# A change to a kernel

A Trainium2 kernel in raw Bass. Each change is traced through the code before it is run; then its result is given, and at the end why.

## The inputs

From the reference program:

~~~python
D_MODEL = 1024
BATCH = 1
SEQ = 512
DEPTH = 2
DEC_BATCH = 1
DEC_SEQ = 32
PAST_LEN = 256
CHUNK = 64
D_MIX = D_MODEL
A_HEADS = 4
A_DV = (D_MIX // 2) // A_HEADS
A_DK = A_DV // 2
A_RANK = 16
A_TAU = 16.0
A_QK = A_HEADS * A_DK
A_VW = A_HEADS * A_DV
B_HEADS = 8
B_HD = (D_MIX // 2) // B_HEADS
B_W = B_HEADS * B_HD
B_LEFT_CHUNKS = 8
B_LEFT = B_LEFT_CHUNKS * CHUNK
REL_CLIP = 128
SPLITS = (A_QK, A_QK, A_VW, A_RANK, A_VW, B_W, B_W, B_W)
N_IN = A_QK + A_QK + A_VW + A_RANK + A_VW + B_W + B_W + B_W
D_FF = 2816
EPS = 1e-6
kernel_name = "hybrid_gla_chunkband_streaming_step"
_drawn_inputs = setup_inputs
def setup_inputs(seed: int = 0) -> dict:
    key = jax.random.key(seed)
    ks = jax.random.split(key, 24)
    nrm = lambda k, shape, scale: jax.random.normal(k, shape, jnp.float32) * scale
    W = min(B_LEFT, PAST_LEN)
    return {
        "x_prompt": nrm(ks[0], (BATCH, SEQ, D_MODEL), 1.0),
        "x_sample": nrm(ks[1], (DEC_BATCH, DEC_SEQ, D_MODEL), 1.0),
        "state_gla": nrm(ks[2], (DEPTH, DEC_BATCH, A_HEADS, A_DK, A_DV), 1.0),
        "cache_k": nrm(ks[3], (DEPTH, DEC_BATCH, W, B_HEADS, B_HD), 1.0),
        "cache_v": nrm(ks[4], (DEPTH, DEC_BATCH, W, B_HEADS, B_HD), 1.0),
        "norm_ffn1": 1.0 + nrm(ks[5], (DEPTH, D_MODEL), 0.02),
        "w_ffn1_gate": nrm(ks[6], (DEPTH, D_MODEL, D_FF), D_MODEL ** -0.5),
        "w_ffn1_up": nrm(ks[7], (DEPTH, D_MODEL, D_FF), D_MODEL ** -0.5),
        "w_ffn1_down": nrm(ks[8], (DEPTH, D_FF, D_MODEL), D_FF ** -0.5),
        "norm_mix": 1.0 + nrm(ks[9], (DEPTH, D_MODEL), 0.02),
        "w_in": nrm(ks[10], (DEPTH, D_MODEL, N_IN), D_MODEL ** -0.5),
        "w_alpha": nrm(ks[11], (DEPTH, A_RANK, A_QK), A_RANK ** -0.5),
        "b_alpha": nrm(ks[12], (DEPTH, A_QK), 0.1),
        "gla_norm": 1.0 + nrm(ks[13], (DEPTH, A_DV), 0.02),
        "attn_bias": nrm(ks[14], (DEPTH, B_HEADS, 2 * REL_CLIP + 1), 0.5),
        "attn_norm": 1.0 + nrm(ks[15], (DEPTH, B_HD), 0.02),
        "w_out": nrm(ks[16], (DEPTH, D_MIX, D_MODEL), D_MIX ** -0.5),
        "norm_ffn2": 1.0 + nrm(ks[17], (DEPTH, D_MODEL), 0.02),
        "w_ffn2_gate": nrm(ks[18], (DEPTH, D_MODEL, D_FF), D_MODEL ** -0.5),
        "w_ffn2_up": nrm(ks[19], (DEPTH, D_MODEL, D_FF), D_MODEL ** -0.5),
        "w_ffn2_down": nrm(ks[20], (DEPTH, D_FF, D_MODEL), D_FF ** -0.5),
        "final_norm": 1.0 + nrm(ks[21], (D_MODEL,), 0.02),
    }
def setup_inputs(seed=0):
    import zlib
    import numpy as np
    out = dict(_drawn_inputs(seed))
    spreads = {}
    factors = {'norm_ffn1': 3.46,
     'gla_norm': 18.368,
     'attn_norm': 11.804,
     'norm_ffn2': 6.444,
     'final_norm': 7.512}
    for name, (base, spread) in spreads.items():
        noise = np.random.default_rng([zlib.crc32(name.encode()), seed]).standard_normal(out[name].shape)
        drawn = base * np.exp(spread * noise) if base else spread * noise
        out[name] = __import__('jax').numpy.asarray(drawn.astype(out[name].dtype))
    for name, factor in factors.items():
        out[name] = (out[name] * factor).astype(out[name].dtype)
    return out
~~~

## The kernel

This version passes the check below. Parts that the changes do not touch are left out, as marked.

~~~python
from contextlib import ExitStack
import concourse.bass as bass
from concourse import mybir
from concourse.alu_op_type import AluOpType as ALU
f32 = mybir.dt.float32
f32r = mybir.dt.float32r
i32 = mybir.dt.int32
ACT = mybir.ActivationFunctionType
AX = mybir.AxisListType
P = 128
DEPTH = 2
D_MODEL = 1024
D_FF = 2816
SEQ, DEC = 512, 32
T = SEQ + DEC
HALF = T // 2
KT = D_MODEL // P
FT = D_FF // P
FINAL_DVE = KT - 2
GROUPS = [(0, 3), (3, 7), (7, 11)]
BLOCKS = FT
SUB = 4 * P
CH = 64
A_HEADS, A_DK, A_DV, RANK = 4, 64, 128, 16
B_HEADS, HD = 8, 64
# ... lines 26 to 28 left out
BAND = 512
EXT = BAND + P
# ... lines 31 to 40 left out
SIDE_UNITS = [("v", j) for j in range(4)] + [(c, j) for j in range(4) for c in "qk"] + [("r", j) for j in range(4)]
# ... lines 42 to 47 left out
def schedule():
# ... lines 49 to 61 left out
    at[(15, 4)] = [("MERGE", 0)]
    at[(15, 5)] = [("MERGE", 1)]
# ... lines 64 to 69 stand in the diff
EVENS_FIRST = [0, 2, 4, 6, 1, 3, 5, 7]
X_SUMS = DOWN_UNITS + KT + DOWN_UNITS
PRODUCTS = ["a11", "a12", "s1", "s2", "s4", "s3", "a22"]
BANK = {"a11": "A", "a12": "B", "s1": "C", "s2": "A", "s4": "C", "s3": "A", "a22": "D"}
TAKEN = ["a11", "s1", "s2", "a22"]
IN_ORDER = [(p, kk) for p in PRODUCTS for kk in range(4)]
FIRST_ORDER = ([(p, kk) for p in ("a11", "a12", "s1") for kk in range(3)] + [(p, 3) for p in ("a11", "a12", "s1")] + [("s2", kk) for kk in range(3)] + [("a22", kk) for kk in range(3)]
# ... lines 77 to 80 left out
    layer, no = divmod(f, 2)
# ... lines 82 to 84 left out
def x_sum(norm, pos):
    layer, n = divmod(norm - 1, 3)
    return layer * X_SUMS + (DOWN_UNITS - KT, DOWN_UNITS, X_SUMS - KT)[n] + pos + 1
# ... lines 88 to 100 left out
VECTORS = {"g1": (DEPTH + 1) * KT, "gm": DEPTH * KT, "g2": DEPTH * KT, "ggla": DEPTH, "gatt": DEPTH, "balpha": 2 * DEPTH}
# ... lines 102 to 113 left out
def encoder_step(nc, xT, bias_rev, vectors,
# ... lines 115 to 117 left out
    with ctx:
        def sb(name, shape, dt=f32, scope=ctx):
            return scope.enter_context(nc.sbuf_tensor(name, shape, dt))
        def sem(name):
            return ctx.enter_context(nc.semaphore(name))
# ... lines 123 to 128 left out
        S = sb("S", [P, T])
        sq_acc = sb("sq_acc", [P, T])
        sq_tmp = sb("sq_tmp", [P, T])
        tmp = sb("tmp", [P, 2, T])
        sil = sb("sil", [P, T])
        ones = sb("ones", [P, P])
        ident = sb("ident", [P, P])
        vec = sb("vec", [P, sum(VECTORS.values())])
        first = {name: sum(list(VECTORS.values())[:n]) for n, name in enumerate(VECTORS)}
        g1, gm, g2, ggla, gatt, balpha = (vec[:, first[name]:first[name] + VECTORS[name]] for name in VECTORS)
        eps = sb("eps", [P, 1])
# ... lines 140 to 148 left out
        with ExitStack() as ffn_scope:
# ... lines 150 to 152 left out
            hl = sb("hl", [P, KT, T], f32r, ffn_scope)
# ... lines 154 to 159 left out
            raw_y = [sb(f"raw_y{s}", [P, 2, SUB], f32, ffn_scope) for s in range(2)]
# ... lines 161 to 167 left out
        bkT = sb("bkT", [P, 4, NKEY])
# ... lines 169 to 188 left out
        first_squares = [ev[:, 1, n, :] for n in range(2)] + [tk[:, 1, n, :, :].rearrange("p a b -> p (a b)") for n in range(2)]
# ... lines 190 to 193 left out
        px = [ctx.enter_context(nc.psum_tensor(f"px{s}", [P, 2, 512], f32)) for s in range(2)]
        skew = nc.dram_tensor("skew", [DEPTH, B_HEADS, P, BAND], f32, kind="Internal").ap()
        ext_dram = nc.dram_tensor("ext_dram", [DEPTH * B_HEADS, EXT], f32, kind="Internal").ap()
        def bank(n):
            return px[(n % 4) // 2][:, n % 2, :]
        def pair(s, side=None):
            return (side or pu)[s][:, :, 0:HALF]
        def sides(f, g):
            return (px, pu) if (g + (f == 2)) % 2 == 0 else (pu, px)
        def block_banks(b):
            f, i = b // BLOCKS, b % BLOCKS // 2
# ... lines 205 to 211 stand in the diff
            return half[:, 0:4, :].rearrange("p a (b t) -> p (a b) t", b=2)
        def combined(z):
            return z[:, :, :].rearrange("p (c k) (b t) -> p c (k b) t", c=4, b=2)
        def two(row):
            return row.rearrange("p (a b) -> p a b", a=2)
        x_loaded = [sem(f"x_loaded{k}") for k in range(KT)]
        sq_made = sem("sq_made")
# ... lines 219 to 221 left out
        skew_stored = sem("skew_stored")
# ... lines 223 to 231 left out
        sq_step = sem("sq_step")
        stats_done = sem("stats_done")
        rms_ready = sem("rms_ready")
        S_ready = sem("S_ready")
        silu_ready = sem("silu_ready")
        y_loaded = [sem(f"y_loaded{s}") for s in range(2)]
# ... lines 238 to 250 left out
        x_summed = sem("x_summed")
        z_staged = sem("z_staged")
        z_part, z_made = sem("z_part"), sem("z_made")
        zb_hi, zb_lo, zt_hi, zt_lo = sem("zb_hi"), sem("zb_lo"), sem("zt_hi"), sem("zt_lo")
        mix_loaded = sem("mix_loaded")
        gla_in = sem("gla_in")
        bias_loaded = [sem(f"bias_loaded{j}") for j in range(B_HEADS // 2)]
# ... lines 258 to 299 left out
        pool_ready = Signal(sem("pool_ready"), ["states", "scores", "zero_oB"] + [("bias", j) for j in range(4)])
# ... lines 301 to 328 left out
        def _(sp):
            x_rows = xT.rearrange("(k p) t -> p k t", p=P)
            sp.dma_start(ext[:, EXT - 2 * REL - 1:EXT], bias_rev).then_inc(ext_loaded, 16)
# ... lines 332 to 340 stand in the diff
                    kind, old = RAW_ORDER[n - 2]
                    if kind == "block":
                        sp.wait_ge(x_lo, old + 1)
                        sp.wait_ge(v_made, old + 1)
                    else:
                        sp.wait_ge(lo_ready, old + 3)
                return raw[n % 2], raw_loaded[n % 2]
            def load(U, columns, src):
                buf, loaded = raw_left(("unit", U))
                rows = RANK if columns == 2 * P else P
                sp.dma_start(buf[0:rows, 0:columns], src).then_inc(loaded, 16)
            def block_loads(b, w):
                buf, loaded = raw_left(("block", b))
                sp.dma_start(buf[:, :], w[0]).then_inc(loaded, 16)
            def side_loads(b, w):
# ... lines 356 to 362 stand in the diff
            def ffn_loads(f, gate_up, down):
                layer = f // 2
                for g, (i0, i1) in enumerate(GROUPS):
                    for i in range(i0, i1):
                        for mat in range(2):
                            if f + i + mat:
                                block_loads(f * BLOCKS + 2 * i + mat, gate_up[layer, i, mat])
# ... lines 370 to 396 left out
            for m in [*range(FINAL_DVE), *range(FINAL_DVE, KT)]:
                sp.wait_ge(*((y_ready, m + 1) if m < FINAL_DVE else (y_ready_pool, m + 1 - FINAL_DVE)))
                sp.dma_start(yT[m * P:(m + 1) * P, :], x[:, m, :]).then_inc(y_stored, 16)
            sp.wait_ge(y_stored, 16 * KT)
            sp.wait_ge(outs, OUTS * DEPTH)
        @block.gpsimd
        def _(pool):
            pool.memset(ones[:, :], 1.0).then_inc(const_made, 1)
            pool.memset(ident[:, :], 0.0).then_inc(const_made, 1)
            pool.memset(eps[:, :], EPS).then_inc(const_made, 1)
# ... lines 407 to 411 left out
            pool.affine_select(out=ident[:, :], in_=ident[:, :], compare_op=ALU.not_equal, fill=1.0,
                               base=0, pattern=[[-1, P]], channel_multiplier=1).then_inc(const_made, 1)
            pool.memset(restart[:, 0:T:CH], 0.0).then_inc(const_made, 1)
            pool.affine_select(out=causal[:, :, :], in_=causal[:, :, :], compare_op=ALU.is_ge, fill=0.0,
# ... lines 416 to 427 stand in the diff
                    pool.wait_ge(sq_step, base + 2 * n - 1)
                    pool.tensor_tensor(sq_tmp[:, :], x[:, m, :], x[:, m, :], ALU.mult).then_inc(sq_step, 1)
                    pool.wait_ge(sq_step, base + 2 * n)
                    pool.tensor_tensor(sq_acc[:, :], sq_acc[:, :], sq_tmp[:, :], ALU.add).then_inc(sq_step, 1)
            def sums(b, gate_up):
                layer, i, mat = b // (2 * BLOCKS), b % BLOCKS // 2, b % 2
# ... lines 434 to 458 stand in the diff
                pool.memset(st[:, :, 0, :], 0.0).then_inc(*pool_ready.of("states"))
                pool.memset(atm[:, :, :, :, :], 0.0).then_inc(*pool_ready.of("scores"))
                wait_for(pool, act_free, layer, ("O", NTT - 1, 1))
                wait_for(pool, state_made, layer, (NTT - 1, 0, 1))
# ... lines 463 to 469 stand in the diff
                    if j == 0:
                        pool.dma_start(cv[:, :, :], values[layer].rearrange("(c p) d -> p c d", p=P)).then_inc(cv_loaded, 16)
                pool.memset(oB[:, NTT - 1, :], 0.0).then_inc(*pool_ready.of("zero_oB"))
                for j in range(4):
                    pool.wait_ge(bias_loaded[j], 16 * layer + 16)
                    pool.memset(bt[0:CH, 2 * j:2 * j + 2, BAND - CH:BAND], NEG * HD ** 0.5)\
                        .then_inc(*pool_ready.of(("bias", j)))
# ... lines 477 to 487 left out
                for j in range(4):
# ... lines 489 to 492 left out
                    wait_for(pool, summed, layer, ("B",) + ITEMS[PAIR_ITEMS * (j + 1) - 1])
# ... lines 494 to 509 stand in the diff
                pool.wait_ge(gained, m + 1 - FINAL_DVE)
                pool.wait_ge(S_ready, 3 * DEPTH + 1)
                pool.tensor_tensor(x[:, m, :], x[:, m, :], S[:, :], ALU.mult).then_inc(y_ready_pool, 1)
        @block.tensor
        def _(pe):
            pe.sem_inc(unit_done, 2)
            def k_products(slot, k, hi, lo, first, last, out=None):
                if out is None:
                    out = pu[slot]
                for n, (w, z) in enumerate(((unit_hi, hi), (unit_hi, lo), (unit_lo, hi))):
                    for a in range(2):
                        mm = pe.matmul(out[:, a, 0:HALF], w[slot][:, k * P:(k + 1) * P],
# ... lines 522 to 524 left out
            def products(U, slot, k_tiles, hi, lo, before_k=None, order=None, freed=None, out=None):
                pe.wait_ge(lo_ready, U + 3)
                pe.wait_ge(evacuated, U + 1)
                for n, k in enumerate(order or range(k_tiles)):
                    if before_k is not None:
                        before_k(n)
                    mm = k_products(slot, k, hi, lo, n == 0, n == k_tiles - 1, out)
                    if freed and n < k_tiles - 1:
                        mm.then_inc(*z_free.of((freed, k)))
# ... lines 534 to 546 stand in the diff
                def before_k(k):
                    pe.wait_ge(z_ready, norm // 3 * KT + (k + 1))
                    if k == KT - 2:
                        pe.wait_ge(evacuated, U + 1)
                        stats(norm)
                products(U, 0, KT, zh, zl, before_k)
            weights = {"a11": (wh[0], wl[0], 0), "a12": (wh[0], wl[0], SUB), "s1": (yh, yl, SUB), "s2": (wh[1], wl[1], 0),
                       "s4": (wh[1], wl[1], SUB), "s3": (yh, yl, 0), "a22": (qh, ql, 0)}
# ... lines 555 to 559 left out
            def block(f, i, mat):
                b = f * BLOCKS + 2 * i + mat
                bc, ad = block_banks(b)
                out = {"A": ad[:, 0, 0:HALF], "B": bc[:, 0, 0:HALF], "C": bc[:, 1, 0:HALF], "D": ad[:, 1, 0:HALF]}
                first = i == 0 and mat == 0
                if any(i == i0 for i0, _ in GROUPS):
                    g = [i0 for i0, _ in GROUPS].index(i)
                    if mat == 1 and down_unit(f, g, 0):
                        pe.wait_ge(evacuated, down_unit(f, g, 0) + 2)
                    elif mat == 0 and b:
# ... lines 570 to 581 stand in the diff
                            pe.wait_ge(taken, copied(b, after_copy[p]))
                    if first:
                        pe.wait_ge(zb_lo if p in ("a11", "a12", "s1") else zt_lo, 4 * f + kk + 1)
                    lhs = slice(at + kk * P, at + (kk + 1) * P)
                    opens = p in ("a11", "a12", "s1", "a22") and kk == 0
                    for n, (w, z) in enumerate(((w_hi, z_hi), (w_hi, z_lo), (w_lo, z_hi))):
                        mm = pe.matmul(out[BANK[p]], w[:, lhs], z[:, c, kk, :], start=(opens and n == 0),
                                       stop=(kk == 3 and n == 2), skip_group_check=True)
                    if kk == 3:
                        mm.then_inc(prod_done, 1)
# ... lines 592 to 595 left out
            def down(f, g):
# ... lines 597 to 601 left out
                for lo, hi in ((0, tiles - 2), (tiles - 2, tiles)):
                    for s in range(2):
                        if lo == 0:
                            pe.wait_ge(lo_ready, U + s + 3)
                        for k in range(lo, hi):
                            if s == 0 and k % 2 == 0:
                                pe.wait_ge(hid_ready, f * (BLOCKS // 2) + i0 + k // 2 + 1)
                            mm = k_products(s, k, hh, hl, k == 0, k == tiles - 1, side[s])
                        if hi == tiles:
                            mm.then_inc(unit_done, 1)
# ... lines 612 to 624 left out
            def transposes(layer, u, blocks, rows_in, rows_out):
                out = use(layer, u)
                for n, b in enumerate(blocks):
                    mm = pe.transpose(out[0:rows_out, n * rows_in:(n + 1) * rows_in], b, ident[0:rows_in, 0:rows_in])
                mm.then_inc(*pe_out.of(u))
            pe.wait_ge(const_made, 11)
            for layer in range(0, DEPTH):
                ffn(2 * layer)
                norm = 3 * layer + 1
# ... lines 634 to 640 left out
                for t, dst in ((0, pu[1]), (1, px[0])):
                    for a in range(2):
                        for n, (w, z) in enumerate(((wh, agh), (wh, agl), (wl, agh))):
                            mm = pe.matmul(dst[:, a, 0:HALF], w[1][0:RANK, t * P:(t + 1) * P],
# ... lines 645 to 774 left out
                for b in range(len(SIDE_UNITS)):
# ... lines 776 to 778 left out
                    last = b == len(SIDE_UNITS) - 1
                    products(layer * UNITS + (SIDE + b), b % 2, KT, zh, zl, before_k,
                             order=MERGE if last else None, freed="side" if last else None)
# ... lines 782 to 800 left out
            pe.wait_ge(evacuated, DEPTH * UNITS + 1)
            stats(3 * DEPTH)
        @block.scalar
        def _(act):
            def split_hi(U, slot, columns, free=None):
                rows = RANK if columns == 2 * P else P
                raw_there(act, ("unit", U))
                act.wait_ge(unit_done, U + 1 if free is None else free + 3)
                act.activation(unit_hi[slot][0:rows, 0:columns], raw_of(("unit", U))[0:rows, 0:columns], ACT.Copy)\
                    .then_inc(hi_ready, 1)
            def norm_hi(m, gain, wait):
                wait()
# ... lines 813 to 820 stand in the diff
                if n and RAW_ORDER[n - 1][0] == "block":
                    act.wait_ge(prod_done, product(b - 1, "a12"))
                elif n:
# ... lines 824 to 833 left out
            def y_split(b):
# ... lines 835 to 837 left out
                act.activation(yh[:, :], raw_y[b % 2][:, :, :].rearrange("p t c -> p (t c)"), ACT.Copy).then_inc(y_hi, 1)
# ... lines 839 to 842 left out
                act.activation(qh[:, :], raw_q[b % 2][:, :], ACT.Copy).then_inc(q_hi, 1)
            def stage(f, kk, gain):
# ... lines 845 to 856 stand in the diff
                act.activation(zxh[:, :, kk, :], staged(f, kk)[:, 0:3, :], ACT.Copy).then_inc(zb_hi, 1)
            def t_split(f, kk):
                act.wait_ge(z_made, 2 * (4 * f + kk) + 2)
                act.activation(combined(zh)[:, :, kk, :], staged(f, kk)[:, 3:7, :], ACT.Copy).then_inc(zt_hi, 1)
            def copy_out(b, p, dst):
                bc, ad = block_banks(b)
                src = {"A": ad[:, 0, 0:HALF], "C": bc[:, 1, 0:HALF], "D": ad[:, 1, 0:HALF]}[BANK[p]]
                act.wait_ge(prod_done, product(b, p))
                act.activation(dst, src, ACT.Copy, scale=-1.0 if p == "s1" else 1.0).then_inc(taken, 1)
            def block_end(b):
# ... lines 867 to 869 left out
                else:
# ... lines 871 to 873 left out
                    if i == i0 and f + i:
                        act.wait_ge(unit_done, down_unit(f, [i0 for i0, _ in GROUPS].index(i0), 0) + 2)
                    act.activation(hh[:, 2 * (i - i0):2 * (i - i0) + 2, :], ev[:, 1, :, :], ACT.Copy).then_inc(hid_hi, 1)
            def block(b, begins, after):
# ... lines 878 to 883 left out
                else:
                    run_split(b, 0)
                copy_out(b, "s1", part[:, 1, 1, :])
# ... lines 887 to 889 left out
                if after is not None:
                    v_split(after)
# ... lines 892 to 904 stand in the diff
                g = [2 * i1 - 1 for _, i1 in GROUPS].index(b % BLOCKS)
                U, columns = down_unit(f, g, n), 2 * (GROUPS[g][1] - GROUPS[g][0]) * P
                raw_there(act, ("unit", U))
                act.wait_ge(prod_done, product(b, ("a12", "s4", "s3")[n]))
                act.activation(unit_hi[n][:, 0:columns], raw_of(("unit", U))[:, 0:columns], ACT.Copy).then_inc(hi_ready, 1)
            def down(f, g):
                U, columns = down_unit(f, g, 0), 2 * (GROUPS[g][1] - GROUPS[g][0]) * P
                last = g == len(GROUPS) - 1
                layer, no = divmod(f, 2)
                after = None if last and f != 1 else first_block(f, g) + columns // P
                for n in range(KT):
# ... lines 916 to 919 left out
                    if after is not None:
                        if n == 3:
                            q_split(after)
                        elif n == 5:
                            act.wait_ge(unit_done, U + 5 + 3)
                            y_split(after)
                        elif n == 6:
                            x_split(after)
# ... lines 928 to 939 stand in the diff
                        block(b, b == f * BLOCKS + 2 * i0, b + 1 if b + 1 < f * BLOCKS + 2 * i1 else None)
# ... lines 941 to 964 stand in the diff
                U = layer * UNITS
                rms_of(3 * layer + 1)
# ... lines 967 to 978 left out
                act.activation(tmp[:, :, :], tmp[:, :, :], ACT.Exp, scale=-1.0).then_inc(*act_gate.of("exp_abs"))
                wait_for(act, act_gate, layer, "exp_abs")
                act.activation(tmp[:, :, :], tmp[:, :, :], ACT.Ln, bias=1.0).then_inc(*act_gate.of("softplus"))
# ... lines 982 to 986 left out
                act.activation(eb[:, :, :], tmp[:, :, :], ACT.Exp, scale=1.0 / TAU).then_inc(*act_gate.of("exp"))
                act.activation(kinv[:, :, :], tmp[:, :, :], ACT.Exp, scale=-1.0 / TAU).then_inc(*act_gate.of("expinv"))
                split_hi(U + ALPHA + 3, 0, KT * P)
                wait_for(act, dve_gate, layer, "end1")
                act.activation(la[:, :, :], la[:, :, :], ACT.Exp, scale=1.0 / TAU).then_inc(*act_gate.of("expend"))
                split_hi(U + ALPHA + 4, 1, KT * P)
                def item_exp(n):
# ... lines 994 to 997 left out
                    act.activation(sc[0:rows, n % 2, 0:nk], sc[0:rows, n % 2, 0:nk], ACT.Exp, scale=-1.0,
                                   bias=nmax[0:rows, qt, h:h + 1],
                                   accum_out=rsum[0:rows, qt, h:h + 1]).then_inc(*exp_done.of((qt, h)))
                def item_probs(n):
# ... lines 1002 to 1005 left out
                    src = bank(use_no[("PT", n)])
# ... lines 1007 to 1015 left out
                def item_out(n):
# ... lines 1017 to 1022 left out
                    act.activation(oB[0:rows, qt, h * HD:(h + 1) * HD], bank(use_no[("PV", n)])[0:rows, 0:HD], ACT.Copy,
                                   scale=rinv[0:rows, qt, h:h + 1]).then_inc(*act_free.of(("PV", n)))
# ... lines 1025 to 1073 left out
                gain = lambda m: g2[:, layer * KT + m:layer * KT + m + 1]
                for n in range(KT):
# ... lines 1076 to 1083 left out
                    elif n == 6:
                        x_split(b)
                        wait_for(act, z_free, layer, ("out", 6))
                        t_split(f, 0)
                        t_split(f, 1)
                    if n % 2:
# ... lines 1090 to 1095 stand in the diff
                ffn(f)
            rms_of(3 * DEPTH)
        @block.vector
        def _(dve):
# ... lines 1100 to 1104 left out
            def norm_lo(m, gain, count):
                dve.wait_ge(zh_ready, count)
                dve.scalar_tensor_tensor(out=zl[:, m, :], in0=x[:, m, :], scalar=gain,
# ... lines 1108 to 1114 stand in the diff
                dve.wait_ge(x_hi, b + 1)
                n = RAW_POS["block", b]
                dve.tensor_tensor(wl[0][:, :], raw[n % 2][:, :], wh[0][:, :].bitcast(f32), ALU.subtract).then_inc(x_lo, 1)
            def y_split(b):
                dve.wait_ge(y_hi, b + 1)
                dve.tensor_tensor(yl[:, :], raw_y[b % 2][:, :, :].rearrange("p t c -> p (t c)"), yh[:, :].bitcast(f32),
# ... lines 1121 to 1127 left out
            def v_sums(b):
# ... lines 1129 to 1133 left out
                dve.tensor_tensor(raw_v[:, 0:SUB], raw_y[b % 2][:, 1, :], raw[n % 2][:, 0:SUB], ALU.add).then_inc(v_part, 1)
# ... lines 1135 to 1140 left out
            def z_first(f, kk):
                zf = staged(f, kk)
                half = [P, 2, HALF]
# ... lines 1144 to 1146 left out
            def z_rest(f, kk):
                zf = staged(f, kk)
                dve.wait_ge(z_part, 4 * f + kk + 1)
                dve.scalar_tensor_tensor(out=zf[:, 4, :], in0=zf[:, 2, :], scalar=-1.0, in1=zf[:, 5, :], op0=ALU.mult,
                                         op1=ALU.subtract).then_inc(z_made, 1)
                dve.wait_ge(z_made, 2 * (4 * f + kk) + 1)
                dve.tensor_tensor(zf[:, 3, :], zf[:, 1, :], zf[:, 4, :], ALU.add).then_inc(z_made, 1)
# ... lines 1154 to 1157 left out
            def t_split(f, kk):
                dve.wait_ge(zt_hi, 4 * f + kk + 1)
                dve.tensor_tensor(combined(zl)[:, :, kk, :], staged(f, kk)[:, 3:7, :],
                                  combined(zh)[:, :, kk, :].bitcast(f32), ALU.subtract).then_inc(zt_lo, 1)
            def quads(b, half):
                bc, ad = block_banks(b)
                part = tk[:, b % 2, half, :, :]
                dve.wait_ge(taken, copied(b, "a22" if half else "s2"))
                dve.wait_ge(prod_done, product(b, "a22" if half else "s4"))
                src = ad[:, 0:1, 0:HALF].to_broadcast([P, 2, HALF]) if half else bc[:, :, 0:HALF]
                dve.tensor_tensor(two(ev[:, b % 2, half, :]), part, src, ALU.subtract if half else ALU.add).then_inc(quad_made, 1)
# ... lines 1169 to 1184 left out
            def block(b, begins, after):
# ... lines 1186 to 1189 left out
                if after is not None:
# ... lines 1191 to 1194 left out
                if after is not None:
                    v_split(after)
# ... lines 1197 to 1203 stand in the diff
                if b % BLOCKS == 0:
                    token_factor(b // BLOCKS // 2 * 3 + b // BLOCKS % 2 * 2)
# ... lines 1206 to 1211 stand in the diff
                split_lo(down_unit(f, g, n), n, 2 * (GROUPS[g][1] - GROUPS[g][0]) * P)
            def down(f, g):
                U, columns = down_unit(f, g, 0), 2 * (GROUPS[g][1] - GROUPS[g][0]) * P
                last = g == len(GROUPS) - 1
                side = sides(f, g)[0]
                layer, no = divmod(f, 2)
                after = None if last and f != 1 else first_block(f, g) + columns // P
                for n, m in enumerate(down_order(f)):
# ... lines 1220 to 1223 left out
                    dve.tensor_tensor(x[:, m, :], x[:, m, :], tmp[:, n % 2, :], ALU.add).then_inc(x_summed, 1)
# ... lines 1225 to 1253 left out
            far = EXT - 2 * REL - 1
            dve.tensor_scalar(ext[:, 0:far], ext[:, far:far + 1].to_broadcast([DEPTH * B_HEADS, far]), HD ** 0.5, None,
                              ALU.mult).then_inc(ext_made, 1)
            dve.wait_ge(ext_made, 1)
            dve.tensor_scalar(ext[:, far:EXT], ext[:, far:EXT], HD ** 0.5, None, ALU.mult).then_inc(ext_made, 1)
# ... lines 1259 to 1281 stand in the diff
            def project(U, slot, dst, columns):
                dve.wait_ge(unit_done, U + 3)
                dve.tensor_tensor(two(dst), pair(slot), two(S[:, :]), ALU.mult).then_inc(evacuated, 1)
                split_lo(U + 2, slot, columns)
            for layer in range(0, DEPTH):
# ... lines 1287 to 1320 left out
                for t in range(2):
                    sums = tmp[:, t, 0:SEQ].rearrange("p (c j) -> p c j", j=CH)
                    dve.tensor_tensor(la[:, t, 0:SEQ].rearrange("p (c j) -> p c j", j=CH),
                                      sums[:, :, CH - 1:CH].to_broadcast([P, SEQ // CH, CH]), sums,
                                      ALU.subtract).then_inc(*dve_gate.of(f"end{t}"))
# ... lines 1326 to 1333 left out
                def gla_scores(tt):
# ... lines 1335 to 1337 left out
                    for par in range(2):
# ... lines 1339 to 1342 left out
                        src = bank(use_no[u])[0:rows, 0:2 * P].rearrange("p (t i) -> p t i", t=2)
                        dve.copy_predicated(atm[0:rows, tt % 2, par, :, 0:rows], causal[0:rows, :, 0:rows].bitcast(i32),
                                            src[:, :, 0:rows]).then_inc(*dve_free.of(u))
# ... lines 1346 to 1412 left out
                        dve.tensor_copy(kend[0:rows, n, :], bank(use_no[("KT", n)])[0:rows, 0:256])\
# ... lines 1414 to 1477 left out
                f = 2 * layer + 1
                b = first_block(f, 0)
# ... lines 1480 to 1486 stand in the diff
                    dve.sem_inc(evacuated, 1)
                    if n < KT - 2:
                        split_lo(U + (OUT + 2 + n), n % 2, KT * P)
                    if n == 2:
# ... lines 1491 to 1500 stand in the diff
                v_split(b)
                t_split(f, 2)
                t_split(f, 3)
                ffn(f)
            token_factor(3 * DEPTH)
            for m in range(FINAL_DVE):
                dve.scalar_tensor_tensor(out=x[:, m, :], in0=x[:, m, :], scalar=g1[:, DEPTH * KT + m:DEPTH * KT + m + 1],
                                         in1=S[:, :], op0=ALU.mult, op1=ALU.mult).then_inc(y_ready, 1)
_OUTS = {"yT": (D_MODEL, T), "gla_prompt": (DEPTH, 2, P, A_DV), "gla_sample": (DEPTH, 2, P, A_DV),
         "new_kT": (DEPTH, 512, T), "new_vT": (DEPTH, 512, T)}
def kernel(x_prompt, x_sample, state_gla, cache_k, cache_v,
# ... lines 1512 to 1523 left out
    def gate_up(g, u):
# ... lines 1525 to 1561 left out
~~~

## The check

Each version is built for the chip and then run in the instruction-level simulator with its race detector on. The run must end, and the outputs must be finite and agree with the reference within bounds. A version can fail by a data race, a semaphore race, a deadlock, NaN or inf, wrong values, a read of memory that it has not written, or a refusal by the build. The simulator fills memory that was never written with NaN and refuses most reads of bytes that still belong to an earlier tile. The race detector takes semaphore waits and drains, with what follows from them, as order. Queue order serves between TensorE's matmuls and transposes, except in the row-tile case below; on another engine it does not order a compute instruction's write after an earlier compute instruction's read, whatever the distance. It also counts as data races, when nothing orders them, two engines on one PSUM bank and 32-partition quadrant, reads included; two matmuls from different row tiles of one tiling mode into one bank and quadrant; and two Pool instructions in which different Q7 cores both read or both write the same 16 partitions, the cores being counted from each operand's start partition. A wait on an engine's compute instruction covers its earlier compute instructions. Most reads of SBUF or PSUM bytes last written under another tensor's name are refused, padding included.

## Change 1, to the kernel above

~~~diff
--- before.py
+++ after.py
@@ -64,6 +64,7 @@
     return at
 SCHEDULE = schedule()
 ORDER = [step for slot in sorted(SCHEDULE) for step in SCHEDULE[slot]]
+SQ_STEPS = 2 * KT - 3
 MERGE = [4, 5, 6, 0, 1, 2, 3, 7]
 PAIRED = [0, 4, 1, 5, 2, 6, 3, 7]
 STRAIGHT = list(range(KT))
@@ -205,7 +206,9 @@
             return sides(f, sum(i >= i0 for i0, _ in GROUPS) - 1)[b % 2]
         def sums_in(norm):
             layer, n = divmod(norm, 3)
-            return px[0] if n == 1 or norm == 3 * DEPTH else sides(2 * layer + n // 2, 0)[1][0]
+            if n == 1 or norm == 3 * DEPTH:
+                return [px[0][:, a, 0:HALF] for a in range(2)]
+            return [half[:, 1, 0:HALF] for half in sides(2 * layer + n // 2, 0)[1]]
         def across(banks):
             return banks[:, :, :].rearrange("p a b -> p (a b)")[:, 0:T]
         def quads(half):
@@ -332,9 +335,12 @@
             sp.dma_start(x[:, 0, :], x_rows[:, 0, :]).then_inc(x_loaded[0], 16)
             sp.dma_start(vec[:, :], vectors).then_inc(vec_loaded, 16)
             for n, k in enumerate(PAIRED[1:]):
-                if n == 3:
+                if n == 1:
                     sp.dma_start(raw[0][:, :], gate_up1[0, 0, 0, 0]).then_inc(raw_loaded[0], 16)
                 sp.dma_start(x[:, k, :], x_rows[:, k, :]).then_inc(x_loaded[k], 16)
+                if n == 2:
+                    sp.dma_start(raw_y[0][:, :, :], gate_up1[0, 0, 0, :, :, 0:SUB].rearrange("t p c -> p t c"))\
+                        .then_inc(y_loaded[0], 16)
             def raw_left(what):
                 n = RAW_POS[what]
                 if n >= 2:
@@ -356,7 +362,9 @@
                 if b >= 2:
                     sp.wait_ge(y_lo, b - 1)
                     sp.wait_ge(v_made, b - 1)
-                sp.dma_start(raw_y[b % 2][:, :, :], w[:, :, 0:SUB].rearrange("t p c -> p t c")).then_inc(y_loaded[b % 2], 16)
+                if b:
+                    sp.dma_start(raw_y[b % 2][:, :, :], w[:, :, 0:SUB].rearrange("t p c -> p t c"))\
+                        .then_inc(y_loaded[b % 2], 16)
                 if b >= 2:
                     sp.wait_ge(q_lo, b - 1)
                 sp.dma_start(raw_q[b % 2][:, :], w[1][:, SUB:2 * SUB]).then_inc(q_loaded[b % 2], 16)
@@ -416,12 +424,10 @@
                                base=0, pattern=[[0, 2], [1, P]], channel_multiplier=-1).then_inc(const_made, 1)
             pool.wait_ge(const_made, 10)
             pool.memset(causal[0:CH, :, CH:P], 0.0).then_inc(const_made, 1)
-            def squares(norm, order, before_last=None):
-                base = (norm - 1) * (2 * KT - 1)
-                for n, m in enumerate(order):
+            def squares(norm, order):
+                base = (norm - 1) * SQ_STEPS
+                for n, m in enumerate(order[:-1]):
                     pool.wait_ge(x_summed, x_sum(norm, n))
-                    if n == KT - 1 and before_last:
-                        pool.wait_ge(zt_lo, before_last)
                     if n == 0:
                         pool.tensor_tensor(sq_acc[:, :], x[:, m, :], x[:, m, :], ALU.mult).then_inc(sq_step, 1)
                         continue
@@ -434,25 +440,24 @@
                 pool.wait_ge(y_loaded[b % 2], 16 * (b // 2 + 1))
                 pool.dma_start(raw_y[b % 2][:, :, :], gate_up[layer, i, mat, 1].rearrange("p (t c) -> p t c", t=2),
                                accum_op=ALU.add).then_inc(y_summed[b % 2], 16)
-            def ffn_sums(f, gate_up, first, end):
-                for b in range(f * BLOCKS + first, f * BLOCKS + end):
-                    sums(b, gate_up)
+            def ffn_sums(f, gate_up):
+                for n in range(2, BLOCKS):
+                    sums(f * BLOCKS + n, gate_up)
+                    if f < 2 and n in (2 * GROUPS[1][0] + 1, 2 * GROUPS[2][0] + 1):
+                        skews(f * B_HEADS + (0 if n < 2 * GROUPS[2][0] else 4))
             for b in range(2):
                 sums(b, gate_up1)
-            ffn_sums(0, gate_up1, 2, BLOCKS // 2)
             pool.wait_ge(ext_made, 2)
             pool.dma_start(ext_dram, ext[:, :]).then_inc(ext_stored, 16)
             pool.wait_ge(ext_stored, 16)
-            for n in range(0, DEPTH * B_HEADS, 2):
-                l, h = n // B_HEADS, n % B_HEADS
-                src = bass.AP(ext_dram.tensor, n * EXT + P - 1, [[EXT, 2], [-1, P], [1, BAND]])
-                pool.dma_start(skew[l, h:h + 2], src).then_inc(skew_stored, 16)
+            def skews(n0):
+                for n in (n0, n0 + 2):
+                    l, h = n // B_HEADS, n % B_HEADS
+                    src = bass.AP(ext_dram.tensor, n * EXT + P - 1, [[EXT, 2], [-1, P], [1, BAND]])
+                    pool.dma_start(skew[l, h:h + 2], src).then_inc(skew_stored, 16)
             for layer in range(0, DEPTH):
                 U = layer * UNITS
-                if layer:
-                    ffn_sums(2 * layer, gate_up1, 2, BLOCKS)
-                else:
-                    ffn_sums(0, gate_up1, BLOCKS // 2, BLOCKS)
+                ffn_sums(2 * layer, gate_up1)
                 squares(3 * layer + 1, STRAIGHT)
                 pool.dma_start(bkT[:, :, 0:CACHE], keysT[layer].rearrange("(j p) t -> p j t", p=P)).then_inc(mix_loaded, 16)
                 pool.dma_start(st_s[:, :, 0, :], state[layer].rearrange("t p v -> p t v")).then_inc(gla_in, 16)
@@ -463,7 +468,7 @@
                 pool.dma_start(gla_prompt[layer].rearrange("t p v -> p t v"), st[:, :, SEQ // CH, :]).then_inc(outs, 16)
                 pool.dma_start(gla_sample[layer].rearrange("t p v -> p t v"), st_s[:, :, 1, :]).then_inc(outs, 16)
                 pool.wait_ge(outs, OUTS * layer + 32)
-                pool.wait_ge(skew_stored, 8 * DEPTH * B_HEADS)
+                pool.wait_ge(skew_stored, 8 * B_HEADS * (layer + 1))
                 for j in range(4):
                     pool.dma_start(bt[:, 2 * j:2 * j + 2, :], skew[layer, 2 * j:2 * j + 2].rearrange("h p c -> p h c"))\
                         .then_inc(bias_loaded[j], 16)
@@ -494,16 +499,17 @@
                     inverse_rms(("B", j), slice(A_HEADS + 2 * j, A_HEADS + 2 * j + 2), HD)
                 for n in range(2):
                     sums(first_block(2 * layer + 1, 0) + n, gate_up2)
-                squares(3 * layer + 2, PAIRED, 4 * (2 * layer + 2))
-                ffn_sums(2 * layer + 1, gate_up2, 2, BLOCKS)
+                squares(3 * layer + 2, PAIRED)
+                ffn_sums(2 * layer + 1, gate_up2)
                 if layer < DEPTH - 1:
                     for n in range(2):
                         sums(first_block(2 * layer + 2, 0) + n, gate_up1)
-                    squares(3 * layer + 3, PAIRED, 4 * (2 * layer + 3))
+                    squares(3 * layer + 3, PAIRED)
                 else:
                     squares(3 * layer + 3, STRAIGHT)
             for m in range(FINAL_DVE, KT):
-                pool.wait_ge(sq_step, 3 * DEPTH * (2 * KT - 1))
+                pool.wait_ge(sq_step, 3 * DEPTH * SQ_STEPS)
+                pool.wait_ge(sq_made, KT + 3 * DEPTH)
                 pool.tensor_scalar(x[:, m, :], x[:, m, :], g1[:, DEPTH * KT + m:DEPTH * KT + m + 1], None, ALU.mult)\
                     .then_inc(gained, 1)
             for m in range(FINAL_DVE, KT):
@@ -534,13 +540,13 @@
                 mm.then_inc(unit_done, 1)
             def stats(norm):
                 if norm:
-                    pe.wait_ge(sq_step, norm * (2 * KT - 1))
-                squares = [sq_acc[:, :]] if norm else first_squares
+                    pe.wait_ge(sq_step, norm * SQ_STEPS)
+                squares = [sq_acc[:, :], sil[:, :]] if norm else first_squares
                 for a in range(2):
                     for n, sq in enumerate(squares):
-                        if norm == 0 and a == 0:
-                            pe.wait_ge(sq_made, n + 1)
-                        mm = pe.matmul(sums_in(norm)[:, a, 0:HALF], ones[:, :], sq[:, a * HALF:(a + 1) * HALF],
+                        if a == 0 and sq is not squares[0] or norm == 0:
+                            pe.wait_ge(sq_made, KT + norm if norm else n + 1)
+                        mm = pe.matmul(sums_in(norm)[a], ones[:, :], sq[:, a * HALF:(a + 1) * HALF],
                                        start=(n == 0), stop=(n == len(squares) - 1))
                 mm.then_inc(stats_done, 1)
             def first_unit(U, norm):
@@ -570,12 +576,12 @@
                         pe.wait_ge(quad_made, 2 * (b - 1) + 2)
                 elif b >= 2:
                     pe.wait_ge(quad_made, 2 * (b - 2) + 2)
-                if i == 0 and mat == 1:
-                    pe.wait_ge(rms_ready, f // 2 * 3 + f % 2 * 2 + 1)
                 for p, kk in FIRST_ORDER if first else IN_ORDER:
                     w_hi, w_lo, at = weights[p]
                     z_hi, z_lo, c = tokens[p]
                     if kk == 0:
+                        if i == 0 and mat == 1 and p == "s1":
+                            pe.wait_ge(rms_ready, 2 * (f // 2 * 3 + f % 2 * 2) + 2)
                         if p in weights_lo:
                             pe.wait_ge(weights_lo[p], b + 1)
                         if p in after_copy:
@@ -813,8 +819,11 @@
                 act.activation(zh[:, m, :], x[:, m, :], ACT.Copy, scale=gain).then_inc(zh_ready, 1)
             def rms_of(norm):
                 act.wait_ge(stats_done, norm + 1)
-                act.activation(two(S[:, :]), sums_in(norm)[:, :, 0:HALF], ACT.Sqrt, bias=eps[:, :],
-                               scale=1.0 / D_MODEL).then_inc(rms_ready, 1)
+                for a, sums in enumerate(sums_in(norm)):
+                    act.activation(S[:, a * HALF:(a + 1) * HALF], sums, ACT.Sqrt, bias=eps[:, :],
+                                   scale=1.0 / D_MODEL).then_inc(rms_ready, 1)
+            def last_square(m):
+                act.activation(sil[:, :], x[:, m, :], ACT.Square).then_inc(sq_made, 1)
             def x_split(b):
                 n = RAW_POS["block", b]
                 raw_there(act, ("block", b))
@@ -845,12 +854,15 @@
                 zf = staged(f, kk)
                 if f == 0:
                     act.wait_ge(x_loaded[kk], 16)
-                    act.wait_ge(x_loaded[kk + 4], 16)
                 else:
-                    act.wait_ge(x_summed, x_sum(f // 2 * 3 + f % 2 * 2, 2 * kk + 1))
+                    act.wait_ge(x_summed, x_sum(f // 2 * 3 + f % 2 * 2, 2 * kk))
                 if f == 2 and kk:
                     act.wait_ge(zt_lo, 4 * f + kk)
                 act.activation(zf[:, 0:8:7, :], two(x[:, kk, :]), ACT.Copy, scale=gain(kk)).then_inc(z_staged, 1)
+                if f:
+                    act.wait_ge(x_summed, x_sum(f // 2 * 3 + f % 2 * 2, 2 * kk + 1))
+                else:
+                    act.wait_ge(x_loaded[kk + 4], 16)
                 act.activation(zf[:, 1:6:4, :], two(x[:, kk + 4, :]), ACT.Copy, scale=gain(kk + 4)).then_inc(z_staged, 1)
             def b_split(f, kk):
                 act.wait_ge(z_part, 4 * f + kk + 1)
@@ -892,13 +904,13 @@
                     y_split(after)
                 else:
                     run_split(b, 1)
-                    run_split(b, 2)
                 if b % BLOCKS == 0:
                     rms_of(b // BLOCKS // 2 * 3 + b // BLOCKS % 2 * 2)
                 copy_out(b, "a22", part[:, 1, 0, :])
                 if after is not None:
                     q_split(after)
                 else:
+                    run_split(b, 2)
                     block_end(b)
             def run_split(b, n):
                 f = b // BLOCKS
@@ -928,12 +940,19 @@
                     if last and no == 0:
                         norm_hi(n, gm[:, layer * KT + n:layer * KT + n + 1],
                                 lambda: act.wait_ge(x_summed, x_sum(3 * layer + 1, n)))
+                        if n == KT - 1:
+                            last_square(n)
                     if last and f == 1 and n % 2:
                         stage(2, n // 2, lambda m: g1[:, KT + m:KT + m + 1])
                         b_split(2, n // 2)
                         t_split(2, n // 2)
                     if after is not None and n == 7:
                         v_split(after)
+                    if last and f == 1 and n == KT - 1:
+                        last_square(PAIRED[-1])
+                    elif last and f == 3 and n == KT - 1:
+                        act.wait_ge(x_summed, x_sum(3 * DEPTH, n))
+                        last_square(n)
             def ffn(f):
                 for g, (i0, i1) in enumerate(GROUPS):
                     for b in range(f * BLOCKS + 2 * i0, f * BLOCKS + 2 * i1):
@@ -941,24 +960,30 @@
                     down(f, g)
             act.wait_ge(vec_loaded, 16)
             gain = lambda m: g1[:, m:m + 1]
+            def square(k):
+                act.activation(first_squares[k], x[:, k, :], ACT.Square).then_inc(sq_made, 1)
             stage(0, 0, gain)
             stage(0, 1, gain)
             b_split(0, 0)
             x_split(0)
             b_split(0, 1)
             stage(0, 2, gain)
+            t_split(0, 0)
+            stage(0, 3, gain)
             b_split(0, 2)
-            stage(0, 3, gain)
+            t_split(0, 1)
             b_split(0, 3)
+            square(0)
             y_split(0)
-            t_split(0, 0)
-            t_split(0, 1)
+            square(1)
+            t_split(0, 2)
+            square(2)
+            square(3)
             v_split(0)
-            t_split(0, 2)
             t_split(0, 3)
             q_split(0)
-            for k in range(KT):
-                act.activation(first_squares[k], x[:, k, :], ACT.Square).then_inc(sq_made, 1)
+            for k in range(4, KT):
+                square(k)
             act.wait_ge(const_made, 11)
             for layer in range(0, DEPTH):
                 ffn(2 * layer)
@@ -1090,6 +1115,7 @@
                         stage(f, n // 2, gain)
                         b_split(f, n // 2)
                 v_split(b)
+                last_square(PAIRED[-1])
                 act.wait_ge(unit_done, U + (OUT + KT + 2))
                 t_split(f, 2)
                 t_split(f, 3)
@@ -1108,7 +1134,7 @@
                                          in1=zh[:, m, :].bitcast(f32), op0=ALU.mult,
                                          op1=ALU.subtract).then_inc(z_ready, 1)
             def token_factor(norm):
-                dve.wait_ge(rms_ready, norm + 1)
+                dve.wait_ge(rms_ready, 2 * norm + 2)
                 dve.reciprocal(S[:, :], S[:, :]).then_inc(S_ready, 1)
                 dve.wait_ge(S_ready, norm + 1)
             def x_split(b):
@@ -1197,7 +1223,6 @@
                     y_split(after)
                 else:
                     run_split(b, 1)
-                    run_split(b, 2)
                 quads(b, 1)
                 if after is not None:
                     q_split(after)
@@ -1206,6 +1231,7 @@
                 block_end(b)
                 if after is None:
                     hidden_lo(b)
+                    run_split(b, 2)
             def run_split(b, n):
                 f = b // BLOCKS
                 g = [2 * i1 - 1 for _, i1 in GROUPS].index(b % BLOCKS)
@@ -1259,23 +1285,23 @@
             dve.wait_ge(vec_loaded, 16)
             z_first(0, 0)
             z_first(0, 1)
+            z_rest(0, 0)
             b_split(0, 0)
             x_split(0)
             b_split(0, 1)
             z_first(0, 2)
+            z_rest(0, 1)
             b_split(0, 2)
             z_first(0, 3)
+            z_rest(0, 2)
             b_split(0, 3)
-            z_rest(0, 0)
+            z_rest(0, 3)
+            t_split(0, 0)
             y_split(0)
-            z_rest(0, 1)
-            t_split(0, 0)
             v_sums(0)
-            z_rest(0, 2)
             t_split(0, 1)
+            t_split(0, 2)
             v_split(0)
-            z_rest(0, 3)
-            t_split(0, 2)
             t_split(0, 3)
             q_split(0)
             dve.wait_ge(const_made, 11)
@@ -1480,7 +1506,6 @@
                 for n, m in enumerate(PAIRED):
                     if n == 7:
                         t_split(f, 0)
-                        t_split(f, 1)
                     dve.wait_ge(unit_done, U + n + (OUT + 3))
                     dve.tensor_tensor(two(x[:, m, :]), pair(n % 2), two(x[:, m, :]), ALU.add).then_inc(x_summed, 1)
                     dve.wait_ge(x_summed, layer * X_SUMS + DOWN_UNITS + n + 1)
@@ -1491,10 +1516,12 @@
                         y_split(b)
                     elif n == 3:
                         q_split(b)
-                    elif n == 5:
+                    elif n == 4:
                         v_sums(b)
                     elif n == 6:
                         x_split(b)
+                    if n == 7:
+                        t_split(f, 1)
                     if n % 2:
                         z_sums(f, n // 2)
                         b_split(f, n // 2)
~~~

### Trace

1. Inventory in diff order.
 - `SQ_STEPS = 2 * KT - 3`.
 - `sums_in` returns two bank slices.
 - SP startup moves `raw[0]` and `raw_y[0]`; `side_loads` skips `raw_y` for b=0.
 - Pool `squares` drops its last row and a `zt_lo` wait; `skews` is spread over `ffn_sums`; `skew_stored` and final `sq_made` waits change.
 - PE `stats` reads `sq_acc` plus `sil`; the `rms_ready` wait moves to `s1`.
 - ACT `rms_of` becomes two instructions; `last_square` writes `sil`; `stage` splits its waits; `run_split(b, 2)`, startup order and `square(k)` move.
 - DVE: `rms_ready` count, `run_split(b, 2)`, startup order, `t_split(f, 1)` and `v_sums` move.

2. Row counts. `order[:-1]` has 7 rows: one increment at n=0 and two for each of six more, 13 = 2·8−3. The base is (norm−1)·13. At n=1 Pool waits base+1 then base+2; at n=6, base+11 then base+12. PE waits norm·13. The counts agree.

3. `last_square` counts. The first squares bring `sq_made` to 8. Calls follow once each in f=0, out of layer 0, f=1, f=2, out of layer 1, f=3. All are on ACT in program order, so KT+norm runs from 9 to 14, matching PE's waits and the final Pool wait of 14.

4. Is x[:,7] complete when squared? For f=0 and 2, `norm_hi(7)` has waited for position 7. In the out loop and f=1, `stage(..., 3)` waits `x_sum(..., 7)` and PAIRED[7]=7. For f=3 an explicit `x_summed` wait stands before it. Each read is covered.

5. Could `sil` still be in use? Any DVE reader in the last FFN block would precede DVE's `x_summed` increments, which ACT has awaited; a wait on an engine's compute instruction, as here, covers that engine's earlier compute instructions. PE reads `sil` in `stats`; ACT next passes `rms_of`, waiting `stats_done`, before later block ends of that FFN. In block 0 the printed `rms_of` precedes the next block's work. The mixer's own uses of `sil` are left out. No visible overlap remains.

6. PSUM banks of the new sums. Block 1 takes `sides(f, 0)[1]`, giving bc and ad. Its C is bc[:,1] and D is ad[:,1], exactly the two new sum slices; A and B are the [:,0] banks. Each [:,a] of [P,2,512] f32 is one 2 KiB bank. Block 1 writes a11 to A and a12 to B without waiting, then waits `rms_ready` at s1 before C; D comes with a22. ACT reads only C and D, so the relaxed wait does not make a bank conflict.

7. Does `stats` overwrite an unread unit? Within `stats` the only wait before its first matmul is `sq_step`, which covers position 6, not 7. For f=1, `sides(1,0)[1]` is pu. Out unit 6 sat in pu[0], unit 7 in pu[1]. The a=0 group writes pu[0][:,1], whose DVE read is finished. Before n=1 PE waits `sq_made`, which follows `x_summed` position 7, and only then a=1 writes pu[1][:,1]. For f=2, `sides(2,0)[1]` is px; f=1's last down side is `sides(1,2)[0]`, px as well, with the same 6/7 split. Norms 1 and 6 use px[0] only, freed at position 6. Every case closes through that a=0 wait.

8. Accumulation: start at n=0 and stop at n=1 in one bank, nothing from PE between them. The Trainium skill's PSUM page says a start clears bits over the bank and written quadrants; the two groups lie in different banks, so neither clears the other.

9. `rms_ready` is now 2 per norm. DVE waits 2·norm+2; PE waits the same for norms 0, 2, 3, 5, giving 2, 6, 8, 12. Norm 1 takes it to 4. Any `rms_ready` wait in left-out lines cannot be judged.

10. Pool skews. f=0: n=7 issues rows 0 and 2, n=15 issues 4 and 6, four DMAs, 64 in all. Layer 0 waits 8·8·1=64 before any f=1 skew is issued; layer 1 waits 128 after all eight. No partial total can mix in later DMAs. `ext_stored` is awaited before the loops, and `skews` is defined before its first call.

11. SP startup. `gate_up1[0, 0, 0, :, :, 0:SUB]` equals the first `w[:, :, 0:SUB]`; the skip for b=0 keeps `y_loaded[0]` at 16 for block 0. No double load.

12. Startup cycle? DVE z_first 0,1 and z_rest 0 need stages 0,1, first on ACT. DVE b0, x, b1 follow ACT's. ACT t0 needs z_rest 0, already issued on DVE; ACT b2 and t1 need z_first 2 and z_rest 1, which DVE issues before its b2. DVE z_first 3 needs ACT stage 3, placed before b2. ACT b3 follows z_first 3 and t2 follows z_rest 2; DVE's later t and weight splits match ACT's y, t2, v, t3, q. It drains. Squares 0–3 go to `ev[:,1]` and `tk[:,1]` after all x waits; squares 4–7 remain after the splits.

13. `v_sums` at n=4: does the raw slot free in time? If block b follows the out units, its predecessor two back is unit OUT+6. DVE runs `split_lo(U + OUT + 6)` at n=4 ahead of the `elif`, satisfying SP's `lo_ready, old + 3`. The exact RAW_ORDER is left out; no printed line blocks this.

14. `run_split(b, 2)`. ACT still waits product s3, preceding a22. DVE moves it past `hidden_lo`, and ACT's `block_end` comes after ACT's split, which needs only raw unit 2; with successive run units that slot is freed by unit 0's early split. No cycle appears. DVE's `t_split(f, 1)` moves later, behind the same `zt_hi` wait.

15. Removed `zt_lo` wait: Pool's later writes are `sq_acc`, `sq_tmp` and `raw_y`, the latter gated by `y_loaded`, itself behind `y_lo` and `v_made`. Final Pool writes x[:,7] only after `sq_made` 14, which follows ACT's read and DVE's add.

16. Weighing: the riskiest new access is the sums matmul into a unit's bank before the last row is summed; the `KT + norm` wait between n=0 and a=1 closes it. Left-out `rms_ready` and raw-order lines leave some doubt. A pass is forecast.

Verdict before the run: it passes the check (chance of passing: 80 in 100).

### Result

The version failed with a data race.

~~~text
RaceCondition: Single-core race (core 0)
WRITE(bkT) without proper synchronization with prior op READ(hl) which is PE instruction #2905, but this WRITE is only synchronized with PE instructions through #2872. The current op is SDMA packets on SWDGE queue 0 (qPoolDynamic) engines 0,1,2,3,4,5,6,7,8,9,10,11,12,13,14,15 (#27 on engine 0).
Prior Instruction I-4795 :  PE Matmult out=[dt.float32@px1_set:[[1024, 128], [1, 272]]] in=[dt.float32r@hl_set+2720:[[4352, 128], [1, 272]], dt.float32r@wh1_set+640:[[1024, 128], [1, 128]]] start_tensor_calc=False stop_tensor_calc=False tile_size=(128, 128) tile_position=(0, 0) 
Current Instruction I-1208 :  PL DMACopy out=[dt.float32@bkT_set:[[3200, 128], [800, 4], [1, 256]]] in=[dt.float32@in_keysT_set:[[256, 128], [32768, 4], [1, 256]]] queue=qPoolDynamic mode=Copy oob_is_err=True cce_op=AluOpType.bypass single_packet=False ant_dge_precooked=False  update:S[mix_loaded]+=16
~~~

## Trying a fix

No step found it; step 15 weighed only the removed `zt_lo` wait. The SWDGE write is Pool's `bkT` load after `squares(3 * layer + 1, STRAIGHT)`. The read of `hl` at 2720 = 5·544, with `wh1` at 640 = 5·128, is tile 5 of the last down unit, into `px1`. At six matmuls per tile it is that unit's 33rd, and 2905 − 33 = 2872: Pool is synchronized exactly through the unit before. `order[:-1]` dropped Pool's wait on position 7 with the row. That wait also kept `bkT`, placed after `ffn_scope` and likely on `hl`'s bytes, behind PE. Pool needs `x_sum(3 * layer + 1, KT - 1)` again, before `bkT`; inside `squares` it would also hold the norms whose successors, `raw_y` sums, have `y_loaded`. The final scaling has `sq_made`.

~~~diff
--- before.py
+++ after.py
@@ -460,4 +460,5 @@
                 ffn_sums(2 * layer, gate_up1)
                 squares(3 * layer + 1, STRAIGHT)
+                pool.wait_ge(x_summed, x_sum(3 * layer + 1, KT - 1))
                 pool.dma_start(bkT[:, :, 0:CACHE], keysT[layer].rearrange("(j p) t -> p j t", p=P)).then_inc(mix_loaded, 16)
                 pool.dma_start(st_s[:, :, 0, :], state[layer].rearrange("t p v -> p t v")).then_inc(gla_in, 16)
~~~

DVE raises `x_summed` for position 7 only after the last down unit's `unit_done`, so all PE reads of `hl` precede `bkT` and the Pool accesses behind it, in both layers. The count is `layer * X_SUMS + DOWN_UNITS`, reached without Pool's help, so no deadlock follows; ACT already waits on it. The residual risk is a second fault in left-out lines, such as an old `rms_ready` count or a slot order. Chance of passing: 88 in 100.

The patched version passed the check.

The run confirms the cause and the restored wait; the patched version was not run on a chip. That `bkT` lies on bytes of `hl`, which the try called likely, is what the message reports. The patch cures the fault and leaves the last row out of Pool's `squares`; `bkT` and `st_s` again load only after the last down sum, as before the change. The forecast's "reached without Pool's help" is false: the blocks need Pool's `raw_y` sums, but Pool issues them all before the wait, so no cycle arises. DVE's wait for `unit_done` in `down` stands in left-out lines; the message, which has Pool synchronized through the unit before, and the pass agree with it. No other printed place needs mending.

## Why change 1 failed

A read by one engine and a write by another engine or a DMA to the same SBUF bytes need an order; the check takes semaphore waits and drains, with what follows from them, as order. Before the change the last trip of `for n, m in enumerate(order):` supplied it, through a wait meant for `x[:, m, :]`: DVE's last increment of `x_summed` stands behind PE's last `unit_done`. The later `sq_step` waits are Pool's own and carry no news of PE. A chip would be exposed too: the Trainium skill's overview says engines run in parallel and unsynchronised access to one memory is a real hazard.

The trace in hindsight. Step 2 ran the shortened loop and counted only `sq_step`: "7 rows", 13 increments. It did not list the wait that left with the eighth row, `pool.wait_ge(x_summed, x_sum(norm, n))` at n=7. Step 15 then took up the removed waits and named only `zt_lo`; its list, "Pool's later writes are `sq_acc`, `sq_tmp` and `raw_y`", leaves out the DMA into `bkT` that follows `squares(3 * layer + 1, STRAIGHT)` and the one into `st_s` after it.

The evidence was printed: `hl` takes the extra argument `ffn_scope`, `bkT` is allocated after that block, and in the failing version no wait stands between `squares` and the DMA. Following Pool past `squares` for layer 0 would have shown that its newest knowledge of PE was the down unit at position 6, while the unit at position 7 could still be reading `hl`.

Step 16 named a PSUM access as the riskiest and forecast a pass. The `sq_made` wait that it relied on concerns PE and gives Pool no order before `bkT`. The last sentence of step 7 is too wide, without harm here: by its own words norms 1 and 6 use a bank pair freed at position 6, which the `sq_step` wait already covers.

To carry over. When a change shortens a loop that carries waits, list the wait of the dropped trip and check what the same engine, and whatever takes its order from that engine, does next, above all a DMA into a buffer that reuses the bytes of a closed allocation scope.
